# A change to a kernel

A Trainium2 kernel in raw Bass. Each change is traced through the code before it is run; then its result is given, and at the end why.

## The inputs

From the reference program:

~~~python
D_MODEL = 1024
BATCH = 1
SEQ = 512
DEPTH = 1
CTX_LEN = 256
GRID_W = 64
NORM_EPS = 1e-6
A_GROUPS = 8
A_WIDTH = 1024
A_GW = A_WIDTH // A_GROUPS
A_CHUNK = 128
B_HEADS = 8
B_HEAD_DIM = 128
B_WIDTH = B_HEADS * B_HEAD_DIM
B_CHUNK = 64
SHORT_CONV = 3
D_FF = 2816
FFN_CONV = 3
OFF_K = 0
OFF_V = OFF_K + B_WIDTH
OFF_BA = OFF_V + B_WIDTH
OFF_Q = OFF_BA + 4 * B_HEADS
OFF_Z = OFF_Q + B_WIDTH
OFF_U = OFF_Z + B_WIDTH
OFF_AV = OFF_U + A_WIDTH
OFF_GA = OFF_AV + A_WIDTH
OFF_GB = OFF_GA + D_MODEL
IN_COLS = OFF_GB + D_MODEL
STATE_COLS = OFF_Q
_first_inputs = first_inputs
_narrow_inputs = first_inputs
DEPTH_2 = 2
HEAD_DIM = 64
NA_HEADS = 8
NA_WIDTH = NA_HEADS * HEAD_DIM
WIN_R = 8
WIN_C = 16
GQA_Q_HEADS = 8
GQA_KV_HEADS = 2
GQA_GROUP = GQA_Q_HEADS // GQA_KV_HEADS
GQA_WIDTH = GQA_Q_HEADS * HEAD_DIM
GQA_KV_WIDTH = GQA_KV_HEADS * HEAD_DIM
Q_BLOCK = 128
ROPE_THETA = 10000.0
ROT_AXIS = HEAD_DIM // 2
EPS = 1e-6
KV_COLS = 2 * NA_WIDTH + 2 * GQA_KV_WIDTH
def setup_inputs(seed=0):
    out = dict(first_inputs(seed))
    for name, value in second_inputs(seed + 1).items():
        if name != "x":
            out[name + "_2"] = value
    return out
def setup_inputs(seed=0):
    import zlib
    import numpy as np
    out = dict(_drawn_inputs(seed))
    spreads = {}
    factors = {'ctx_2': 8.0,
     'b_ada_2': 8.0,
     'norm_g_2': 8.0,
     'q_norm_a_2': 8.0,
     'k_norm_a_2': 8.0,
     'q_norm_b_2': 8.0,
     'k_norm_b_2': 8.0,
     'rpb_2': 8.0}
    for name, (base, spread) in spreads.items():
        noise = np.random.default_rng([zlib.crc32(name.encode()), seed]).standard_normal(out[name].shape)
        drawn = base * np.exp(spread * noise) if base else spread * noise
        out[name] = jnp.asarray(drawn.astype(out[name].dtype))
    for name, factor in factors.items():
        out[name] = (out[name] * factor).astype(out[name].dtype)
    return out
~~~

## The kernel

This version passes the check below. Parts that the changes do not touch are left out, as marked.

~~~python
from contextlib import ExitStack
import concourse.bass as bass
import numpy as np
from concourse import mybir
F32 = mybir.dt.float32
ACT = mybir.ActivationFunctionType
ALU = mybir.AluOpType
AX_X = mybir.AxisListType.X
P = 128
D = 1024
KT = D // P
SEQ, CTX = 512, 256
TOK = SEQ + CTX
XC, CC = SEQ // P, CTX // P
CH = XC + CC
HEADS = 8
LEVELS = 6
HP = P // 2
FF = 2816
FT = FF // P
GRID_W = 64
NAW = 512
HD = 64
PAIRS = 4
ROWS = SEQ // GRID_W
NEAR = 256
NEAR_ORDER = (0, 3, 1, 2)
NEAR_AT = (0, 64, 192, 256)
NEAR_TABLE = (0, 1, 1, 2)
EPS = 1e-6
RING = 4
SLOT = 1024
NEG = -1e30
FREE = 1
CTX_HEADS = (0, 1, 2, 3, 12)
START = {"G": 2, "u": 4, "xo": 4, "xd": 4, "b2_z": 4, "b2_xo": 8}
STREAMED = (0, 1, 2, 4)
SUMS = {0: KT + 1, 1: 2 * KT + 2, 2: 3 * KT + 4, 4: 4 * KT + 5}
PRODUCTS = {1: 0, 2: KT, 4: 3 * KT}
T_PRE = 0
T_HEAD = T_PRE + 16
T_VA = T_HEAD + 4 * HEADS
T_U = T_VA + 8
T_MERGE = T_U + 8
T_OUT = T_MERGE + 32
T_UP = T_OUT + 8
T_DOWN = T_UP + 2 * FT
T_B2 = T_DOWN + 24
L_VA, L_QK, L_BQK, L_VB, L_Z, L_MERGE, L_OUT, L_ALL = 0, 4, 12, 17, 18, 26, 50, 58
T_ALL = T_B2 + 2 * L_ALL
MOD_RING = 4
B_GATE1, B_NORM2, B_ADA, B_ALL = 0, 8, 32, 80
VEC = {}
# ... lines 54 to 59 left out
NV = _n
CON1 = {}
_n = 0
for _name, _w in (("level", LEVELS * 2 * HP), ("id64", HP), ("tri", 2 * P), ("sel", 16), ("sum4", 32)):
    CON1[_name] = _n
# ... lines 65 to 72 left out
def build(nc, a_stream, a_vecs, a_ident, a_con1, a_con2, a_x, a_ctx, a_ctx2, a_wba, a_lnrows, a_ws, a_bs, a_bias,
          a_mods, a_conds, a_out):
    ctx = ExitStack()
    with ctx:
        arena = ctx.enter_context(nc.sbuf_tensor("arena", [P, 53000], F32))
        psum = ctx.enter_context(nc.psum_tensor("psum", [P, 8, 512], F32))
        sems = {}
        def s(name):
            if name not in sems:
                sems[name] = ctx.enter_context(nc.semaphore(name))
            return sems[name]
        class Region:
            def __init__(self, start, end):
                self.at, self.end = start, end
            def take(self, *shape):
                n = 1
                for d in shape:
                    n *= d
                v = arena[:, self.at:self.at + n]
                self.at += n
                assert self.at <= self.end, (self.at, self.end)
                if len(shape) == 2:
                    v = v.rearrange("p (a b) -> p a b", a=shape[0])
                elif len(shape) == 3:
                    v = v.rearrange("p (a b c) -> p a b c", a=shape[0], b=shape[1])
                return v
        def flat2(v):
            return v.rearrange("p a b -> p (a b)")
        keep = Region(0, 53000)
        vecs = keep.take(NV)
        ident = keep.take(P)
        ones = keep.take(P)
        ring = keep.take(RING, SLOT)
        X = keep.take(KT, TOK)
        H = keep.take(KT, TOK)
# ... lines 108 to 115 left out
        HERE = keep.at
        b1 = Region(HERE, 53000)
        OB = b1.take(HEADS, SEQ)
        U = b1.take(8, SEQ)
        VA = b1.take(XC, D)
        hp = Region(HERE + HEADS * SEQ, 53000)
        con1 = hp.take(NC1)
        gA = hp.take(4, CH, 2 * HEADS)
        gcT = hp.take(TOK)
        cbk, cbv, cbq = hp.take(TOK), hp.take(TOK), hp.take(SEQ)
        hp_sk = hp.at
        sk, sq, sv = hp.take(TOK), hp.take(SEQ), hp.take(TOK)
        sqk, sqq = hp.take(TOK), hp.take(SEQ)
        kT, qT = hp.take(TOK), hp.take(SEQ)
        ktok, vtok = hp.take(CH, P), hp.take(CH, P)
        gm = hp.take(TOK)
        sc = hp.take(4, CH, 2)
        eR = hp.take(2, TOK)
        E = hp.take(12, P)
        M_at = hp.at
        M = hp.take(12, HP)
        Mo = hp.take(CH, HP)
        A = hp.take(12, HP)
# ... lines 139 to 144 left out
        QKE = skv.rearrange("p (a b) -> p a b", a=2)
        qg = hp.take(2, SEQ)
        S_AT = hp.at
        S = hp.take(2, 6, P)
# ... lines 149 to 157 left out
        gt = arena[:, M_at:M_at + 12 * CH * 16].rearrange("p (a c n) -> p a c n", a=12, c=CH)
# ... lines 159 to 166 left out
        MG = VA.rearrange("p a (b c) -> p (a b) c", c=SEQ)
# ... lines 168 to 173 left out
        G = fp.take(FT, SEQ)
# ... lines 175 to 181 left out
        KA = sp2.take(PAIRS, TOK)
        ATT = sp2.take(2 * PAIRS, TOK)
        KB = sp2.take(TOK)
# ... lines 185 to 190 left out
        PT = sp2.take(2, 3 * SEQ)
# ... lines 192 to 200 left out
        KQ = arena[:, kq_at:kq_at + 12 * TOK].rearrange("p (a b) -> p a b", b=TOK)
        bqk = [ATT[:, PAIRS + j:PAIRS + j + 1, :] if j < 4 else KB[:, None, :] for j in range(5)]
        def vec(name, j=0, n=1):
            return vecs[:, VEC[name] + j:VEC[name] + j + n]
        def vecd(name, j):
            return vecs[:, bass.ds(VEC[name] + j, 1)]
# ... lines 207 to 209 left out
        tri = con1[:, CON1["tri"]:CON1["tri"] + 2 * P].rearrange("p (d c) -> p d c", d=2)
        def flat(ap):
            return ap.rearrange("p a b -> p (a b)")
        def coff(c):
            return c * P
        def tile_of(d, c):
            return 4 * d + c if c < XC else 2 * XC + 2 * d + (c - XC)
        def side(h):
            return slice(HP * h, HP * h + HP)
        LB = (2, 4, 3)
        def walk(d):
            return [4, 5, 0, 1, 2, 3] if d == 0 else [5, 4, 3, 2, 1, 0]
# ... lines 222 to 225 left out
        def units(l):
            blocks = [(0, b) for b in range(XC)], [(0, b) for b in NEAR_ORDER]
            return [(p, q, b) for p in range(2 * PAIRS) for q, b in blocks[p < PAIRS] + ([(1, 0)] if l == 0 else [])]
        def last(x):
            p, q, b = x
            return q or b == (NEAR_ORDER[-1] if p < PAIRS else XC - 1)
        def unit_base(l):
            return 0 if l == 0 else len(units(0))
        def far(x):
            return x[0] >= PAIRS and not x[1]
        def far_before(l, u):
            return PAIRS * XC * l + sum(1 for x in units(l)[:u] if far(x))
        def tx_before(l, u):
            return sum(1 + far(x) for x in (units(0) if l else []) + units(l)[:u])
        def att_before(l, p):
            return 2 * p if l == 0 else 4 * PAIRS + p
        def biased(p, q):
            return p < PAIRS and not q
        def half(a):
            return slice(HD * a, HD * a + HD)
        UNIT = 3 * SEQ
        def score_banks(l, u):
            near = PAIRS * (XC + 1 - l)
            at = 2 * ((u - near) % 3) if u < near else 3 * ((u - near) % 2)
            return flat(psum[:, at:at + 3 if u >= near else at + 2, :])
        def stat(u, a, b2=None):
            return 4 * (u % 2) + (a if b2 is None else CC * a + b2)
        def score_at(a):
            return (SEQ + CTX) * a
        def chunk_at(a, c):
            return 2 * SEQ * a + c * P if c < XC else SEQ + CTX * a + (c - XC) * P
        def slot2(j):
            return 2 * (j % 4), 2 * (j % 4) + 1
        block = ctx.enter_context(nc.Block())
        @block.sync
        def _(sp):
            for t in range(RING):
                sp.dma_start(ring[:, t, :], a_stream[t]).then_inc(s(f"ring{t}"), 16)
            with sp.Fori(1, T_ALL // RING) as i:
                for t in range(RING):
                    sp.wait_ge(s("used"), RING * i + t - (RING - 1))
                    sp.dma_start(ring[:, t, :], a_stream[RING * i + t]).then_inc(s(f"ring{t}"), 16)
            sp.wait_ge(s("b2_xo"), 3 * KT + 8)
            sp.dma_start(a_out, X[:, :, 0:SEQ]).then_inc(s("stored"), 16)
            sp.wait_ge(s("stored"), 16)
        def weights(pe, t, i=None, per=0):
            if i is None:
                pe.wait_ge(s(f"ring{t % RING}"), 16 * (t // RING + 1))
            else:
                pe.wait_ge(s(f"ring{t % RING}"), 16 * (t // RING + 1) + (16 * per // RING) * i)
            return ring[:, t % RING, :]
        @block.tensor
        def _(pe):
            def mm(out, lhsT, rhs, start=True, stop=True):
                return pe.matmul(out, lhsT, rhs, start=start, stop=stop, skip_group_check=True)
            def product(t, rhs, bank, ctx_bank=None, i=None, per=0, kt=KT, k0=0, first=True, last=True,
                        ready=None):
                w = weights(pe, t, i, per)
                for k in range(kt):
                    if ready is not None:
                        pe.wait_ge(s(ready[0]), ready[1] + k + 1)
                    wk = w[:, k * P:(k + 1) * P]
                    m = mm(psum[:, bank, 0:SEQ], wk, rhs[:, k0 + k, 0:SEQ], first and k == 0, last and k == kt - 1)
                    if ctx_bank is not None:
                        m = mm(psum[:, ctx_bank, 0:CTX], wk, rhs[:, k0 + k, SEQ:TOK], k == 0, k == kt - 1)
                m.then_inc(s("used"), 1)
            def norm_sums(n, banks, wide):
                if n in STREAMED:
                    pe.wait_ge(s("sqsum"), SUMS[n])
                    m = mm(psum[:, banks[0], 0:SEQ], ones, sqb[:, 1, 0:SEQ])
                    if wide:
                        m = mm(psum[:, banks[1], 0:CTX], ones, sqb[:, 1, SEQ:TOK])
                    m.then_inc(s("nsum"), 1)
            def steps(t, ks, bank, ctx_bank, i):
                w = weights(pe, t + 4 * i)
                for k in ks:
                    wk = w[:, k * P:(k + 1) * P]
                    m = mm(psum[:, bank, 0:SEQ], wk, H[:, k, 0:SEQ], k == 0, k == KT - 1)
                    if ctx_bank is not None:
                        m = mm(psum[:, ctx_bank, 0:CTX], wk, H[:, k, SEQ:TOK], k == 0, k == KT - 1)
                if k == KT - 1:
                    m.then_inc(s("used"), 1)
            pe.wait_ge(s("ones"), 2)
            pe.wait_ge(s("cond"), 2)
            for t in range(16):
# ... lines 311 to 343 left out
            for d in range(2):
                mm(psum[:, 3, 192 + 48 * d:240 + 48 * d], tri[:, d, :], gt[:, 0, :, 8 * d:8 * d + 8])
            mm(psum[:, 3, 288:384], ones, flat(gt[:, 0])).then_inc(s("gcum"), 1)
            steps(T_HEAD + 1, range(0, 1), 4, None, 0)
            pe.wait_ge(s("gc"), 2)
            for c in range(CH):
                for r in (0, 32):
                    m = mm(psum[r:r + 16, 2 if c >= XC else 5, (c % 4) * P:(c % 4 + 1) * P], gt[:, 1, c, :], ident)
            m.then_inc(s("gcum"), 1)
            steps(T_HEAD + 1, range(1, KT), 4, None, 0)
            pe.wait_ge(s("gates"), 1)
            pe.wait_ge(s("Tz"), 5)
            def next_k(n, i):
                if i == HEADS - 1:
                    return
                k, part = divmod(n, 2)
                wk = weights(pe, T_HEAD + 4 * (i + 1))[:, k * P:(k + 1) * P]
                if part:
                    m = mm(psum[:, 1, 0:CTX], wk, H[:, k, SEQ:TOK], k == 0, k == KT - 1)
                else:
                    m = mm(psum[:, 0, 0:SEQ], wk, H[:, k, 0:SEQ], k == 0, k == KT - 1)
                if n == 2 * KT - 1:
                    m.then_inc(s("used"), 1)
            def gate_piece(n, i):
                k, part = divmod(n, 2)
                wk = weights(pe, T_HEAD + 4 * i + 3)[:, k * P:(k + 1) * P]
                m = mm(psum[:, 7, CTX * part:CTX * part + CTX], wk, H[:, k, CTX * part:CTX * part + CTX],
                       n == 0, k == KT - 1)
                if n == 2 * KT - 1:
                    m.then_inc(s("used"), 1)
            def decay_rows(i, d, hi):
                r = slice(32 * d, 32 * d + 16)
                if hi:
                    return mm(psum[:, 3, CTX * d:CTX * d + CTX], ones[r, :], gm[r, SEQ:TOK])
                return mm(psum[:, 2 + 3 * d, :], ones[r, :], gm[r, 0:SEQ])
            def out_sum(i):
                pe.wait_ge(s("osq"), i + 1)
                mm(psum[:, 4, :], ones, osq).then_inc(s("osum"), 1)
            for i in range(HEADS):
                pe.wait_ge(s("gm"), i + 1)
                for d in range(2):
                    decay_rows(i, d, False).then_inc(s("R"), 1)
                decay_rows(i, 0, True).then_inc(s("R"), 1)
                if i:
                    out_sum(i - 1)
                pe.wait_ge(s("R"), 4 * i + 3)
                decay_rows(i, 1, True).then_inc(s("R"), 1)
                if i:
                    pe.wait_ge(s("oln"), i)
                    steps(T_HEAD + 1, range(KT), 4, None, i)
                if i == 0:
                    steps(T_HEAD + 2, range(0, 5), 6, 7, i)
                pe.wait_ge(s("squares"), 2 * i + 1)
                mm(psum[:, 0, :], ones, sqk[:, 0:SEQ])
                mm(psum[:, 1, 0:CTX], ones, sqk[:, SEQ:TOK]).then_inc(s("ssum"), 1)
                if i:
                    pe.wait_ge(s("ob"), i + FREE)
                    steps(T_HEAD + 2, range(0, 5), 6, 7, i)
                pe.wait_ge(s("kq"), 2 * i + 1)
                for c in range(CH):
                    kc = kT[:, coff(c):coff(c) + P]
                    m = mm(psum[:, c // 4, (c % 4) * P:(c % 4 + 1) * P], kc, kc)
                m.then_inc(s("kk"), 1)
                pe.wait_ge(s("E"), 3 * i + 3)
                for c in range(XC):
                    pe.transpose(psum[:, 5, c * P:(c + 1) * P], kT[:, coff(c):coff(c) + P], ident)
                for c in range(CC):
                    m = pe.transpose(psum[:, 3, c * P:(c + 1) * P], kT[:, coff(XC + c):coff(XC + c) + P], ident)
                m.then_inc(s("ktr"), 1)
                pe.wait_ge(s("squares"), 2 * i + 2)
                mm(psum[:, 4, :], ones, sqq[:, 0:SEQ]).then_inc(s("ssum"), 1)
                steps(T_HEAD + 2, range(5, KT), 6, 7, i)
                pe.wait_ge(s("ln"), 2 * i + 2)
# ... lines 417 to 570 left out
            def attention(l):
                us, g = units(l), unit_base(l)
                def scores(u):
# ... lines 574 to 581 left out
                    def part(a, at, to, lo, hi):
                        K = KA[half(a), p, lo:hi] if p < PAIRS else KB[half(a), lo:hi]
                        return mm(out[:, to:to + hi - lo], ATT[half(a), p, at:at + P], K)
# ... lines 585 to 603 left out
                    def turn(at):
                        return pe.transpose(out[:, at:at + P], Pr[:, u % 2, at:at + P], ident)
# ... lines 606 to 626 left out
                    def weight(a, c):
                        cols = slice(p * P + HD * a, p * P + HD * a + HD)
                        if not near or c >= XC:
                            return VAt[:, c, cols] if p < PAIRS else VBt[:, c, half(a)]
                        j = NEAR_AT[b] // P + c
                        return VAs[:, j, cols] if b in (1, 2) else VAt[:, j, cols]
                    def prob_at(a, c, b2):
                        if q:
                            return SEQ * a + CTX * b2 + (c - XC) * P
                        if near:
                            return SEQ * a + (c if c < XC else c - XC + NEAR // P) * P
                        return chunk_at(a, c)
# ... lines 639 to 662 left out
            for l in range(2):
                wide = l == 0
                T0 = T_B2 + L_ALL * l
                L = f"{l}"
# ... lines 667 to 678 left out
                def rotate(r):
                    pe.wait_ge(s("b2_qk"), 13 * l + 8 + r + 1 + FREE)
                    if r:
                        pe.wait_ge(s("b2_rs"), 5 * l + r)
                    rhs = ATT[:, PAIRS + r, 0:SEQ] if r < 4 else KB[:, 0:SEQ]
                    mm(psum[:, 6, :], rotT, rhs).then_inc(s("b2_rot"), 1)
                def head_sum(n):
                    pe.wait_ge(s("b2_hsq"), 13 * l + n + 1)
                    pe.wait_ge(s("b2_hrn"), 13 * l + n + FREE)
                    m = mm(psum[:, 4, :], halfones, hsq[:, n % 2, 0:SEQ])
                    if wide or n in CTX_HEADS:
                        m = mm(psum[:, 5, 0:CTX], halfones, hsq[:, n % 2, SEQ:TOK])
                    m.then_inc(s("b2_hsum"), 1)
# ... lines 692 to 751 left out
        def _(act):
# ... lines 753 to 757 left out
            def norm_root(n, banks, wide, eps=vec("eps"), ctx_eps=vec("eps"), to=rnorm):
                act.preload_act_table_set("natural_log_exp_and_others")
                act.wait_ge(s("nsum"), n + 1)
                m = f(to[:, 0:SEQ], psum[:, banks[0], :], ACT.Ln, bias=eps, scale=1.0 / D)
                if wide:
                    m = f(to[:, SEQ:TOK], psum[:, banks[1], 0:CTX], ACT.Ln, bias=ctx_eps, scale=1.0 / D)
                m.then_inc(s("nln"), 1)
                act.wait_ge(s("nln"), n + 1)
                w = TOK if wide else SEQ
                f(to[:, 0:w], to[:, 0:w], ACT.Exp, scale=-0.5).then_inc(s("rnorm"), 1)
            def norm_shift(h0, parts, shift):
                for k in range(KT):
                    act.wait_ge(s("Hs"), h0 + k + 1)
                    for (a, b, j) in parts:
                        m = f(H[:, k, a:b], H[:, k, a:b], ACT.Identity, bias=shift[:, k, j:j + 1])
                    m.then_inc(s("H"), 1)
# ... lines 774 to 776 left out
            act.wait_ge(s("vecs"), 16)
            f(flat(gt[:, 2])[:, 0:16], vec("cond", 0, 16), ACT.Tanh, scale=0.5).then_inc(s("condt"), 1)
            act.wait_ge(s("x_in"), 32)
            for k in range(KT):
# ... lines 781 to 785 left out
            act.wait_ge(s("front"), 2)
            f(ba_rows[:, 0:SEQ], psum[:, 5, :], ACT.Copy).then_inc(s("front_rows"), 1)
            act.wait_ge(s("front"), 3)
            ba = psum[:, 3, 0:192].rearrange("p (c n) -> p c n", c=CH)
# ... lines 790 to 792 left out
            act.wait_ge(s("gab"), 1)
            f(gt[:, 6], gt[:, 5], ACT.Exp, scale=-1.0).then_inc(s("gab"), 1)
            f(vec("alog", 0, 16), vec("alog", 0, 16), ACT.Exp).then_inc(s("gab"), 1)
            act.wait_ge(s("gs"), 1)
            f(gt[:, 8], gt[:, 7], ACT.Ln).then_inc(s("gln"), 1)
            act.wait_ge(s("gs"), 10)
            f(gt[:, 4], gt[:, 3], ACT.Ln).then_inc(s("gln"), 1)
            act.wait_ge(s("gc"), 2)
            f(gt[:, 9], gt[:, 1], ACT.Exp).then_inc(s("gex"), 1)
            f(gt[:, 10], gt[:, 11], ACT.Exp).then_inc(s("gex"), 1)
            act.wait_ge(s("gcum"), 2)
            act.wait_ge(s("Tz"), 5)
            for r in (0, 32):
                f(gcT[r:r + 16, 0:SEQ], psum[r:r + 16, 5, :], ACT.Copy)
                f(gcT[r:r + 16, SEQ:TOK], psum[r:r + 16, 2, 0:CTX], ACT.Copy).then_inc(s("gcTs"), 1)
            for i in range(HEADS):
                def centre(j, cb, bank, cbank, vj):
                    act.wait_ge(s("used"), T_HEAD + 4 * i + j + 1)
                    w1 = vecd("conv", 24 + 8 * vj + i)
                    m = f(cb[:, 0:SEQ], psum[:, bank, :], ACT.Copy, scale=w1)
                    if cbank is not None:
                        m = f(cb[:, SEQ:TOK], psum[:, cbank, 0:CTX], ACT.Copy, scale=w1)
                    m.then_inc(s("centre"), 1)
                def half_silu(j, dst, cb):
                    act.wait_ge(s("conv"), 3 * i + j + 1)
                    f(dst, cb, ACT.Tanh, scale=0.5).then_inc(s("tanh"), 1)
                centre(0, cbk, 0, 1, 0)
                act.wait_ge(s("R"), 4 * i + 4)
                f(eR[:, 0, 0:SEQ], psum[:, 2, :], ACT.Exp)
                f(eR[:, 1, 0:SEQ], psum[:, 5, :], ACT.Exp)
                f(eR[:, :, SEQ:TOK], psum[:, 3, :].rearrange("p (d c) -> p d c", d=2), ACT.Exp).then_inc(s("eR"), 1)
                half_silu(0, sk, cbk)
                act.wait_ge(s("silu"), 4 * i + 1)
                f(sqk, sk, ACT.Square).then_inc(s("squares"), 1)
                for g in range(3):
                    act.wait_ge(s("Et"), 3 * i + g + 1)
                    Eg = flat(E[:, 4 * g:4 * g + 4, :])
                    f(Eg, Eg, ACT.Exp).then_inc(s("E"), 1)
                    if g == 0:
                        act.wait_ge(s("ob"), i + FREE)
                        centre(1, cbq, 4, None, 2)
# ... lines 834 to 838 left out
                act.wait_ge(s("ln"), 2 * i + 1)
                f(sqk, sqk, ACT.Exp, scale=-0.5).then_inc(s("rn"), 1)
                act.wait_ge(s("silu"), 4 * i + 2)
                f(sqq, sq, ACT.Square).then_inc(s("squares"), 1)
                act.wait_ge(s("ssum"), 2 * i + 2)
                f(sqq, psum[:, 4, :], ACT.Ln, bias=vec("eps", 1)).then_inc(s("ln"), 1)
                act.wait_ge(s("ln"), 2 * i + 2)
                f(sqq, sqq, ACT.Exp, scale=-0.5, bias=vec("eps", 2)).then_inc(s("rn"), 1)
                centre(2, cbv, 6, 7, 1)
                for l in range(1, LEVELS):
                    for g in range(3):
                        act.wait_ge(s("W"), 36 * i + 6 * l + 2 * g + 2)
                        f(flat(Wt[:, 4 * g:4 * g + 4, :]), psum[:, LB[g], 0:CTX], ACT.Copy).then_inc(s("Wt"), 1)
                    if l == 2:
                        half_silu(2, sv, cbv)
# ... lines 854 to 858 left out
                for q, (c0, n) in enumerate(((0, XC), (XC, CC))):
                    act.wait_ge(s("Wx"), 4 * i + 2 * q + 2)
                    f(flat(Wo[:, c0:c0 + n, :]), psum[:, 1 + 2 * q, 0:n * HP], ACT.Copy).then_inc(s("Wo"), 1)
                for q, (c0, n) in enumerate(((0, XC), (XC, CC))):
                    act.wait_ge(s("Tx"), 4 * i + 2 * q + 2)
# ... lines 864 to 866 left out
                for n in range(CH):
# ... lines 868 to 873 left out
                    for d in range(2):
                        c = walk(d)[n]
                        if c < XC:
                            f(Vn[:, d, c, :], psum[:, 3 + 2 * d, 0:P], ACT.Copy).then_inc(s("Vc"), 1)
                act.wait_ge(s("used"), T_HEAD + 4 * i + 4)
                f(z2, psum[:, 7, :], ACT.Tanh, scale=0.5).then_inc(s("tanh"), 1)
# ... lines 880 to 884 left out
                act.wait_ge(s("oln"), i + 1)
                f(orn, orn, ACT.Exp, scale=-0.5, bias=vec("eps", 3)).then_inc(s("orn"), 1)
            act.wait_ge(s("ob"), HEADS + FREE)
            act.dma_start(X[:, :, SEQ:TOK], a_ctx2).then_inc(s("b2load"), 16)
            act.dma_start(lnrows, a_lnrows.to_broadcast([P, 2, D])).then_inc(s("mixload"), 16)
            act.dma_start(wsT, a_ws).then_inc(s("mixload"), 16)
            act.dma_start(bsr[0:1], a_bs).then_inc(s("mixload"), 32)
            act.dma_start(cb, a_conds.to_broadcast([P, 3, D])).then_inc(s("mixload"), 16)
            act.wait_ge(s("mixload"), 16 * 5)
            f(flat2(cbt), flat2(cb), ACT.Tanh, scale=0.5).then_inc(s("condt"), 1)
# ... lines 895 to 952 left out
                def evict(u):
                    for a in range(1 + far(us[u])):
                        act.wait_ge(s("at_tx"), tx_before(l, u) + a + 1)
                        if g + u >= 2:
                            act.wait_ge(s("at_pv"), 2 * (g + u - 1))
                        at = 2 * SEQ * a
                        f(PT[:, u % 2, at:at + SEQ], score_banks(l, u)[:, at:at + SEQ], ACT.Copy)\
                            .then_inc(s("at_ptx"), 1)
# ... lines 961 to 973 left out
                def copy_sums(u):
                    p, q, b = us[u]
                    act.wait_ge(s("at_rs"), 2 * (g + u + 1))
                    act.wait_ge(s("at_att"), att_before(l, p) + q)
                    w = CTX if q else SEQ
                    f(rsum[:, 0:w], psum[:, 7, 0:w], ACT.Copy).then_inc(s("at_rc"), 1)
# ... lines 980 to 986 left out
            for l in range(2):
# ... lines 988 to 990 left out
                L = f"{l}"
# ... lines 992 to 1026 left out
        def _(dve):
# ... lines 1028 to 1033 left out
            def bc2(v, n):
                return v[:, :, None].to_broadcast([P, n, 2])
            def gain_times_scale(n, gain, scale):
                stt(gmod, scale, 1.0, bc2(gain, KT), ALU.add, ALU.mult).then_inc(s("gmod"), 1)
                dve.wait_ge(s("gmod"), n + 1)
            def squares_begin(n):
                if n:
                    dve.wait_ge(s("rnorm"), n)
                dve.memset(sqb[:, 1, :], 0.0).then_inc(s("sqsum"), 1)
            def squares_add(n, k, w):
                at = SUMS[n] - KT
                xk = X[:, bass.ds(k, 1), 0:w]
                dve.wait_ge(s("sqsum"), k + at)
                tt(sqb[:, 0:1, 0:w], xk, xk, ALU.mult).then_inc(s("sq"), 1)
                dve.wait_ge(s("sq"), k + PRODUCTS[n] + 1)
                tt(sqb[:, 1:2, 0:w], sqb[:, 1:2, 0:w], sqb[:, 0:1, 0:w], ALU.add).then_inc(s("sqsum"), 1)
            def squares_twice(k):
                at, done = SUMS[2] - KT, PRODUCTS[2]
                xk, x2, gain = X[:, bass.ds(k, 1), 0:SEQ], sqb[:, 0, 0:SEQ], fgain[:, bass.ds(k, 1)]
                dve.wait_ge(s("sqsum"), k + at)
                dve.wait_ge(s("sq"), 2 * k + done)
                tt(x2[:, None, :], xk, xk, ALU.mult).then_inc(s("sq"), 1)
                dve.wait_ge(s("sq"), 2 * k + done + 1)
                stt(sqb[:, 1, 0:SEQ], x2, gain, sqb[:, 1, 0:SEQ], ALU.mult, ALU.add).then_inc(s("sqsum"), 1)
                tt(plain_sum, plain_sum, x2, ALU.add).then_inc(s("sq"), 1)
            def norm_scale(n, parts):
                dve.wait_ge(s("rnorm"), n + 1)
                for k in range(KT):
                    for (a, b, j) in parts:
                        h, x, r = H[:, k, a:b], X[:, k, a:b], rnorm[:, a:b]
                        if n >= 2 and not a:
                            h = h.rearrange("p (c r) -> p c r", r=ROWS)
                            x, r = (v.rearrange("p (r c) -> p c r", r=ROWS) for v in (x, r))
                        m = stt(h, x, gmod[:, k, j:j + 1], r, ALU.mult, ALU.mult)
                    m.then_inc(s("Hs"), 1)
            dve.memset(modT[:, 16:48, 1:2], 0.0)
            dve.memset(condp, 0.0).then_inc(s("ones"), 1)
            dve.memset(ones, 1.0).then_inc(s("ones"), 1)
            dve.wait_ge(s("condt"), 1)
            dve.wait_ge(s("ones"), 2)
            cnd = condp[:, :, 0:2]
            stt(cnd, flat(gt[:, 2])[:, 0:16].rearrange("p (k c) -> p k c", c=2), 1.0,
                vec("cond", 0, 16).rearrange("p (k c) -> p k c", c=2), ALU.add, ALU.mult).then_inc(s("cond"), 1)
            dve.wait_ge(s("cond"), 1)
            ts(cnd, cnd, 0.5, None, ALU.mult).then_inc(s("cond"), 1)
            squares_begin(0)
            for k in range(KT):
# ... lines 1081 to 1100 left out
            dve.wait_ge(s("gab"), 3)
            ts(gt[:, 7], gt[:, 6], 1.0, None, ALU.add).then_inc(s("gs"), 1)
            dve.wait_ge(s("gs"), 1)
            ts(gt[:, 9], gt[:, 7], -1.0, 6e-8, ALU.add, ALU.max).then_inc(s("gs"), 1)
            dve.wait_ge(s("gs"), 2)
            dve.reciprocal(gt[:, 10], gt[:, 9]).then_inc(s("gs"), 1)
# ... lines 1107 to 1119 left out
            dve.wait_ge(s("gs"), 9)
            ts(gt[:, 0], gt[:, 0], -128.0, None, ALU.max).then_inc(s("g"), 1)
            ts(gt[:, 3], gA[:, 0], 1e-30, None, ALU.max).then_inc(s("gs"), 1)
            dve.wait_ge(s("gcum"), 1)
            dve.tensor_copy(gt[:, 1, :, 0:8], psum[:, 3, 192:240].rearrange("p (c n) -> p c n", c=CH))
# ... lines 1125 to 1129 left out
            tt(gt[:, 11], psum[:, 3, 288:384].rearrange("p (c n) -> p c n", c=CH), gt[:, 1], ALU.subtract)\
                .then_inc(s("gc"), 1)
            dve.wait_ge(s("gex"), 2)
            ts(gA[:, 2], gt[:, 9], -1.0, None, ALU.mult)
            tt(gA[:, 3], gA[:, 0], gt[:, 10], ALU.mult).then_inc(s("gates"), 1)
            dve.wait_ge(s("gates"), 1)
            dve.wait_ge(s("gcTs"), 2)
            gAf = gA.rearrange("p k c n -> p (k c n)").rearrange("p (m h) -> p m h", h=HEADS)
            def head_decays(i):
                ts(gm[0:48, :], gcT[0:48, :], con1[0:48, bass.ds(CON1["sel"] + i, 1)], None, ALU.mult).then_inc(s("gm"), 1)
            head_decays(0)
            for i in range(HEADS):
                def outer_taps(j, cb, bank, cbank, at, vj):
                    w0, w2 = vecd("conv", 8 * vj + i), vecd("conv", 48 + 8 * vj + i)
                    parts = [(psum[:, bank, :], cb[:, 0:SEQ], SEQ)]
                    if cbank is not None:
                        parts.append((psum[:, cbank, 0:CTX], cb[:, SEQ:TOK], CTX))
                    dve.wait_ge(s("centre"), 3 * i + j + 1)
                    for p, c, n in parts:
                        stt(c[:, 1:n], p[:, 0:n - 1], w0, c[:, 1:n], ALU.mult, ALU.add).then_inc(s("tap"), 1)
                    dve.wait_ge(s("tap"), 5 * i + at + len(parts))
                    for p, c, n in parts:
                        m = stt(c[:, 0:n - 1], p[:, 1:n], w2, c[:, 0:n - 1], ALU.mult, ALU.add)
                    m.then_inc(s("conv"), 1)
                def silu(j, dst, src):
                    dve.wait_ge(s("tanh"), 4 * i + j + 1)
                    stt(dst, dst, 1.0, src, ALU.add, ALU.mult).then_inc(s("silu"), 1)
                dve.tensor_copy(sc.rearrange("p k c d -> p (k c d)")[:, :, None], gAf[:, :, bass.ds(i, 1)])\
                    .then_inc(s("scal"), 1)
                dve.wait_ge(s("scal"), i + 1)
                outer_taps(0, cbk, 0, 1, 0, 0)
                silu(0, sk, cbk)
                dve.wait_ge(s("eR"), i + 1)
                for g, bank in enumerate((2, 5, 3)):
                    for t in range(4):
                        d, c = (g, t) if g < 2 else (t // 2, XC + t % 2)
                        m = ts(E[:, 4 * g + t, :], psum[:, bank, t * P:(t + 1) * P], sc[:, 1, c, d:d + 1], 0.0,
                               ALU.add, ALU.min)
                    m.then_inc(s("Et"), 1)
                outer_taps(1, cbq, 4, None, 2, 2)
                silu(1, sq, cbq)
                dve.wait_ge(s("rn"), 2 * i + 1)
                tt(kT, sk, sqk, ALU.mult).then_inc(s("kq"), 1)
                dve.wait_ge(s("kk"), i + 1)
# ... lines 1174 to 1189 left out
                dve.wait_ge(s("ktr"), i + 1)
                dve.tensor_copy(flat(ktok[:, XC:CH, :]), psum[:, 3, 0:CTX]).then_inc(s("ktok"), 1)
                identb = id64[:, None, :].to_broadcast([P, 4, HP])
                for l in range(LEVELS):
# ... lines 1194 to 1222 left out
                    elif l == 3:
                        dve.tensor_copy(flat(ktok[:, 0:XC, :]), psum[:, 5, :]).then_inc(s("ktok"), 1)
                        dve.wait_ge(s("qk"), i + 1)
                        for d in range(2):
                            tt(QKE[:, d, :], psum[:, 1, :], flat(E[:, 4 * d:4 * d + 4, :]), ALU.mult)\
                                .then_inc(s("qke"), 1)
                    elif l == 5:
                        for d in range(2):
                            dve.wait_ge(s("kq"), 2 * i + 2)
                            tt(qg[:, d, :], qT, eR[:, d, 0:SEQ], ALU.mult).then_inc(s("qg"), 1)
                    elif l == 4:
                        head_decays(i + 1)
                for q, (c0, n) in enumerate(((0, XC), (XC, CC))):
                    dve.wait_ge(s("Tx"), 4 * i + 2 * q + 2)
                    ts(Tm[side(0), tile_of(0, c0):tile_of(0, c0) + n, side(1)],
                       psum[side(0), 1 + 2 * q, 0:n * HP].rearrange("p (a b) -> p a b", a=n), -1.0, None, ALU.mult)\
                        .then_inc(s("T0"), 1)
                for n in range(CH):
# ... lines 1241 to 1264 left out
            def mod_block(b, dst, conds, i=None, per=0):
                ready = 16 * (b // MOD_RING + 1)
                dve.wait_ge(s(f"mring{b % MOD_RING}"), ready if i is None else ready + (16 * per // MOD_RING) * i)
                slot = mring[:, b % MOD_RING, :]
                if len(conds) == 2:
                    dve.wait_ge(s("mod_used"), b - 1 if i is None else b - 1 + per * i)
                for x, c in conds:
                    m = stt(mjunk[:, b % 2, :] if x < len(conds) - 1 else slot, slot, 0.5, cb[:, c, :],
                            ALU.mult, ALU.mult, accum_out=dst(x))
                m.then_inc(s("mod_used"), 1)
            def add_bias(n_blocks, dst, name, at, n, w):
                dve.wait_ge(s("mod_used"), n_blocks)
                tt(dst[:, at:at + n, 0:w], dst[:, at:at + n, 0:w], vec(name, at, n)[:, :, None].to_broadcast([P, n, w]),
                   ALU.add).then_inc(s("biased"), 1)
# ... lines 1279 to 1284 left out
            dve.wait_ge(s("vm"), 1)
            ts(vst[:, 1, :], vst[:, 0, :], -1.0 / D, None, ALU.mult).then_inc(s("vmean"), 1)
            dve.wait_ge(s("vroot"), 2)
            dve.wait_ge(s("mixload"), 16 * 5)
# ... lines 1289 to 1373 left out
            def last_norm(k):
                if k == 0:
                    dve.wait_ge(s("rnorm"), 4)
                stt(X[:, k, 0:SEQ], X[:, k, 0:SEQ], vec("final", k), plain_root, ALU.mult, ALU.mult).then_inc(s("xf"), 1)
            def head_raw(l, n, dst):
                b = 2 * (n % 2)
                dve.wait_ge(s("used"), T_B2 + L_ALL * l + L_QK + n + 1)
                m = dve.tensor_copy(dst[..., 0:SEQ], psum[:, b:b + 1, :])
                if l == 0 or n in CTX_HEADS:
                    m = dve.tensor_copy(dst[..., SEQ:TOK], psum[:, b + 1:b + 2, 0:CTX])
                m.then_inc(s("b2_raw"), 1)
            def head_scale(l, n, dst):
                w = TOK if l == 0 or n in CTX_HEADS else SEQ
                dve.wait_ge(s("b2_hex"), 13 * l + n + 1)
                dve.wait_ge(s("b2_raw"), 13 * l + n + 1 + FREE)
                stt(dst[..., 0:w], dst[..., 0:w], vec("qk_gain", 4 * l + (n // 4 if n < 12 else 3)),
                    hrn[:, n % 2, None, 0:w], ALU.mult, ALU.mult).then_inc(s("b2_qk"), 1)
# ... lines 1391 to 1416 left out
                def evict(u):
                    dve.wait_ge(s("at_tc"), g + u + 1)
                    if g + u >= 2:
                        dve.wait_ge(s("at_pv"), 2 * (g + u - 1))
                    dve.tensor_copy(PT[:, u % 2, SEQ:2 * SEQ], score_banks(l, u)[:, SEQ:2 * SEQ]).then_inc(s("at_ptc"), 1)
                def recip(u):
                    o, n = stat(u, 0), 4 if us[u][1] else 2
                    dve.wait_ge(s("at_P"), 2 * (g + u) + 2)
                    dve.reciprocal(st[:, 2, o:o + n], st[:, 1, o:o + n]).then_inc(s("at_ri"), 1)
                def to_att(u):
                    p, q, b = us[u]
                    dve.wait_ge(s("at_rc"), att_before(l, p) + q + 1)
                    w, at = (CTX, SEQ) if q else (SEQ, 0)
                    stt(ATT[:, p, at:at + w], psum[:, 6, 0:w], 0.5, rsum[:, 0:w], ALU.mult, ALU.mult)\
                        .then_inc(s("at_att"), 1)
# ... lines 1432 to 1439 left out
            for l in range(2):
                wide = l == 0
                T0 = T_B2 + L_ALL * l
                L = f"{l}"
# ... lines 1444 to 1451 left out
                for j in range(2):
                    g = vec("qk_gain", 4 * l + 1 + j)
                    ts(g, g, -HD ** -0.5, None, ALU.mult).then_inc(s("b2_gain"), 1)
                dve.wait_ge(s("b2_gain"), 2 * l + 2)
                blocks = [KQ[:, n:n + 1, :] if n < 8 else bqk[n - 8] for n in range(13)]
# ... lines 1457 to 1487 left out
                with dve.Fori(0, 2) as i:
                    for j in range(4):
# ... lines 1490 to 1501 left out
                        tt(MG2[:, n, 0:w_], ma2[:, 0:1, 0:w_], ma2[:, 1:2, 0:w_], ALU.add).then_inc(s("b2_mg"), 1)
                ts(gate, adaT[:, 24 * l + 16:24 * l + 24, :], 0.5, None, ALU.mult).then_inc(s("gate"), 1)
                dve.wait_ge(s("gate"), 5 + l)
                if l == 0:
# ... lines 1506 to 1522 left out
                            squares_add(4, 4 * i + j, TOK)
        @block.gpsimd
        def _(pool):
            pool.dma_start(ident, a_ident).then_inc(s("small"), 16)
            pool.dma_start(wba, a_wba).then_inc(s("small"), 16)
            pool.dma_start(con1, a_con1).then_inc(s("small"), 16)
            pool.memset(gcT[0:64, :], 0.0).then_inc(s("Tz"), 1)
            for g in range(3):
                for d in ((0,), (1,), (0, 1))[g]:
                    t0 = 4 * g if g < 2 else 8 + 2 * d
                    pool.memset(Tm[side(1 - d), t0:t0 + (4 if g < 2 else 2), side(d)], 0.0).then_inc(s("Tz"), 1)
            for i in range(HEADS):
                for d in range(2):
                    pool.wait_ge(s("E"), 3 * i + d + 1)
                    Ed = E[:, 4 * d:4 * d + 4, :]
                    pool.tensor_tensor(Ed, Ed, tri[:, d, None, :].to_broadcast([P, 4, P]), ALU.mult).then_inc(s("Em"), 1)
                for l in range(LEVELS):
                    for g in range(3):
                        pool.wait_ge(s("M"), 3 * i + g + 1)
                        if l:
                            pool.wait_ge(s("W"), 36 * i + 6 * (l - 1) + 2 * g + 2)
                        if l == 1:
                            pool.wait_ge(s("TU"), 18 * i + g + 1)
                        if g < 2:
                            pool.tensor_tensor(A[:, 4 * g:4 * g + 4, :], M[:, 4 * g:4 * g + 4, :],
                                               level[:, l, g, None, :].to_broadcast([P, 4, HP]), ALU.mult)\
                                .then_inc(s("A"), 1)
                        else:
                            a4 = A[:, 8:12, :].rearrange("p (d c) n -> p d c n", d=2)
                            m4 = M[:, 8:12, :].rearrange("p (d c) n -> p d c n", d=2)
                            pool.tensor_tensor(a4, m4, level[:, l, :, None, :].to_broadcast([P, 2, 2, HP]),
                                               ALU.mult).then_inc(s("A"), 1)
            pool.wait_ge(s("ob"), HEADS + FREE)
            for t in range(MOD_RING):
                pool.dma_start(mring[:, t, :], a_mods[t]).then_inc(s(f"mring{t}"), 16)
            with pool.Fori(1, B_ALL // MOD_RING) as i:
                for t in range(MOD_RING):
                    pool.wait_ge(s("mod_used"), MOD_RING * i + t - (MOD_RING - 1))
                    pool.dma_start(mring[:, t, :], a_mods[MOD_RING * i + t]).then_inc(s(f"mring{t}"), 16)
            for l in range(2):
                us, g = units(l), unit_base(l)
                def load_tables(p):
                    for a in range(2):
                        pool.dma_start(table[:, 2 * (p % 2) + a, :], a_bias[l, 2 * p + a])\
                            .then_inc(s(f"at_table{p % 2}"), 16)
                pool.wait_ge(s("b2_qk"), 13 * l + 1 + FREE)
                def negate_tables(p):
                    pool.wait_ge(s(f"at_table{p % 2}"), 32 * (p // 2 + 1) + 32 * (PAIRS // 2) * l)
                    t = flat(table[:, 2 * (p % 2):2 * (p % 2) + 2, :])
                    pool.tensor_scalar(t, t, -1.0, None, ALU.mult).then_inc(s("at_neg"), 1)
                load_tables(0)
                load_tables(1)
                negate_tables(0)
                negate_tables(1)
                pool.wait_ge(s("b2_va"), CH * l + XC)
                pool.dma_start(VAs[0:HP], VAt[HP:P, 0:3, :]).then_inc(s("at_vs"), 16)
                pool.dma_start(VAs[HP:P], VAt[0:HP, 1:4, :]).then_inc(s("at_vs"), 16)
                for u in range(len(us)):
                    p, q, b = us[u]
                    if 1 <= p < PAIRS - 1 and (q, b) == (0, 0):
                        pool.wait_ge(s("at_mx"), 2 * (g + u - (1 if l == 0 else 0)))
                        load_tables(p + 1)
                    if 1 <= p < PAIRS - 1 and (q, b) == (0, 1):
                        negate_tables(p + 1)
def fm(v):
    return np.ascontiguousarray(v.reshape(-1, P, v.shape[-1]).transpose(1, 0, 2))
def cols(v):
    return v.reshape(-1, P).T
def wblocks(w):
    k, n = w.shape
    return w.reshape(k // P, P, n // P, P).transpose(2, 1, 0, 3).reshape(n // P, P, k)
def wide_blocks(w):
    return w.reshape(4, 2, P, w.shape[1]).transpose(0, 2, 1, 3).reshape(4, P, 2 * w.shape[1])
# ... lines 1596 to 1623 left out
def pack_mods(a):
    return np.concatenate([a["w_mod"][0][:, 2048:], a["w_ada_2"][0], a["w_ada_2"][1]], axis=1).T.reshape(B_ALL, P, D)
def pair_heads(w, axis):
    order = [h * HD + np.arange(HD) for j in range(PAIRS) for h in (j, PAIRS + j)]
    return np.take(w, np.concatenate(order), axis=axis)
def pack_layer(a, l, z):
    sizes = (512, 512, 128, 128, 512, 512, 512, 512, 1024, 1024)
    cuts = np.cumsum(sizes)[:-1]
    ak, av, bk, bv, aq, bq, az, bz, ga, gb = np.split(a["w_in_2"][l], cuts, axis=1)
    bq, bz = pair_heads(bq, 1), pair_heads(bz, 1)
    woa, wob = wblocks(a["w_o_a_2"][l]), wblocks(pair_heads(a["w_o_b_2"][l], 0))
    ga, gb, wo = wblocks(ga), wblocks(gb), wblocks(a["w_out_2"][l])
    out = [*wide_blocks(av), *wblocks(ak), *wblocks(aq), *wblocks(bq), *wblocks(bk), *wblocks(bv),
           *wblocks(az), *wblocks(bz)]
    for n in range(KT):
        out += [ga[n], gb[n], np.concatenate([woa[n], wob[n]], axis=1)]
    return out + list(wo)
def position_bias(rpb):
    p, j = np.arange(P), np.arange(NEAR)
    out = np.empty((rpb.shape[0], P, 3, NEAR), np.float32)
    for n, b in enumerate((0, 1, 3)):
        c, r = (16 * b + p // ROWS)[:, None], (p % ROWS)[:, None]
        kc, kr = (NEAR_AT[b] // ROWS + j // ROWS)[None], (j % ROWS)[None]
        start = np.clip(c - 8, 0, GRID_W - 16)
        inside = (kc >= start) & (kc < start + 16)
        got = rpb[:, kr - r + 7, np.clip(kc - c + 15, 0, 30)]
        out[:, :, n] = np.where(inside[None], got, np.float32(NEG))
    return out.reshape(rpb.shape[0], P, 3 * NEAR)
# ... lines 1652 to 1654 left out
    con1 = np.zeros((P, NC1), np.float32)
# ... lines 1656 to 1682 left out
def pack_vecs(a):
# ... lines 1684 to 1686 left out
    parts = {
# ... lines 1688 to 1694 left out
        "qk_gain": np.stack([np.tile(a[n][l], 2) for l in range(2)
# ... lines 1696 to 1699 left out
def kernel(**inputs):
# ... lines 1701 to 1703 left out
    con1, con2 = constants()
# ... lines 1705 to 1714 left out
    args = [nc.dram_tensor("in_" + n, v.shape, F32, kind="ExternalInput").ap() for n, v in arrays.items()]
    out = nc.dram_tensor("out", (P, KT, SEQ), F32, kind="ExternalOutput").ap()
# ... lines 1717 to 1720 left out
~~~

## The check

Each version is built for the chip and then run in the instruction-level simulator with its race detector on. The run must end, and the outputs must be finite and agree with the reference within bounds. A version can fail by a data race, a semaphore race, a deadlock, NaN or inf, wrong values, a read of memory that it has not written, or a refusal by the build. The simulator fills memory that was never written with NaN and refuses most reads of bytes that still belong to an earlier tile.

## Change 1, to the kernel above

~~~diff
--- before.py
+++ after.py
@@ -76,6 +76,7 @@
     with ctx:
         arena = ctx.enter_context(nc.sbuf_tensor("arena", [P, 53000], F32))
         psum = ctx.enter_context(nc.psum_tensor("psum", [P, 8, 512], F32))
+        gc_rows = nc.dram_tensor("gc_rows", (2 * HEADS, TOK), F32).ap()
         sems = {}
         def s(name):
             if name not in sems:
@@ -128,7 +129,7 @@
         sqk, sqq = hp.take(TOK), hp.take(SEQ)
         kT, qT = hp.take(TOK), hp.take(SEQ)
         ktok, vtok = hp.take(CH, P), hp.take(CH, P)
-        gm = hp.take(TOK)
+        decay = hp.take(4, TOK)
         sc = hp.take(4, CH, 2)
         eR = hp.take(2, TOK)
         E = hp.take(12, P)
@@ -254,6 +255,8 @@
             return (SEQ + CTX) * a
         def chunk_at(a, c):
             return 2 * SEQ * a + c * P if c < XC else SEQ + CTX * a + (c - XC) * P
+        def decays(i):
+            return flat(decay[:, 2 * (i % 2):2 * (i % 2) + 2, :])
         def slot2(j):
             return 2 * (j % 4), 2 * (j % 4) + 1
         block = ctx.enter_context(nc.Block())
@@ -347,12 +350,11 @@
             steps(T_HEAD + 1, range(0, 1), 4, None, 0)
             pe.wait_ge(s("gc"), 2)
             for c in range(CH):
-                for r in (0, 32):
-                    m = mm(psum[r:r + 16, 2 if c >= XC else 5, (c % 4) * P:(c % 4 + 1) * P], gt[:, 1, c, :], ident)
+                m = mm(psum[0:16, 2 if c >= XC else 5, (c % 4) * P:(c % 4 + 1) * P], gt[:, 1, c, :], ident)
             m.then_inc(s("gcum"), 1)
             steps(T_HEAD + 1, range(1, KT), 4, None, 0)
             pe.wait_ge(s("gates"), 1)
-            pe.wait_ge(s("Tz"), 5)
+            pe.wait_ge(s("Tz"), 4)
             def next_k(n, i):
                 if i == HEADS - 1:
                     return
@@ -371,23 +373,12 @@
                        n == 0, k == KT - 1)
                 if n == 2 * KT - 1:
                     m.then_inc(s("used"), 1)
-            def decay_rows(i, d, hi):
-                r = slice(32 * d, 32 * d + 16)
-                if hi:
-                    return mm(psum[:, 3, CTX * d:CTX * d + CTX], ones[r, :], gm[r, SEQ:TOK])
-                return mm(psum[:, 2 + 3 * d, :], ones[r, :], gm[r, 0:SEQ])
             def out_sum(i):
                 pe.wait_ge(s("osq"), i + 1)
                 mm(psum[:, 4, :], ones, osq).then_inc(s("osum"), 1)
             for i in range(HEADS):
-                pe.wait_ge(s("gm"), i + 1)
-                for d in range(2):
-                    decay_rows(i, d, False).then_inc(s("R"), 1)
-                decay_rows(i, 0, True).then_inc(s("R"), 1)
                 if i:
                     out_sum(i - 1)
-                pe.wait_ge(s("R"), 4 * i + 3)
-                decay_rows(i, 1, True).then_inc(s("R"), 1)
                 if i:
                     pe.wait_ge(s("oln"), i)
                     steps(T_HEAD + 1, range(KT), 4, None, i)
@@ -404,7 +395,6 @@
                     kc = kT[:, coff(c):coff(c) + P]
                     m = mm(psum[:, c // 4, (c % 4) * P:(c % 4 + 1) * P], kc, kc)
                 m.then_inc(s("kk"), 1)
-                pe.wait_ge(s("E"), 3 * i + 3)
                 for c in range(XC):
                     pe.transpose(psum[:, 5, c * P:(c + 1) * P], kT[:, coff(c):coff(c) + P], ident)
                 for c in range(CC):
@@ -801,10 +791,8 @@
             f(gt[:, 9], gt[:, 1], ACT.Exp).then_inc(s("gex"), 1)
             f(gt[:, 10], gt[:, 11], ACT.Exp).then_inc(s("gex"), 1)
             act.wait_ge(s("gcum"), 2)
-            act.wait_ge(s("Tz"), 5)
-            for r in (0, 32):
-                f(gcT[r:r + 16, 0:SEQ], psum[r:r + 16, 5, :], ACT.Copy)
-                f(gcT[r:r + 16, SEQ:TOK], psum[r:r + 16, 2, 0:CTX], ACT.Copy).then_inc(s("gcTs"), 1)
+            f(gcT[0:16, 0:SEQ], psum[0:16, 5, :], ACT.Copy)
+            f(gcT[0:16, SEQ:TOK], psum[0:16, 2, 0:CTX], ACT.Copy).then_inc(s("gcTs"), 1)
             for i in range(HEADS):
                 def centre(j, cb, bank, cbank, vj):
                     act.wait_ge(s("used"), T_HEAD + 4 * i + j + 1)
@@ -817,13 +805,11 @@
                     act.wait_ge(s("conv"), 3 * i + j + 1)
                     f(dst, cb, ACT.Tanh, scale=0.5).then_inc(s("tanh"), 1)
                 centre(0, cbk, 0, 1, 0)
-                act.wait_ge(s("R"), 4 * i + 4)
-                f(eR[:, 0, 0:SEQ], psum[:, 2, :], ACT.Exp)
-                f(eR[:, 1, 0:SEQ], psum[:, 5, :], ACT.Exp)
-                f(eR[:, :, SEQ:TOK], psum[:, 3, :].rearrange("p (d c) -> p d c", d=2), ACT.Exp).then_inc(s("eR"), 1)
                 half_silu(0, sk, cbk)
                 act.wait_ge(s("silu"), 4 * i + 1)
                 f(sqk, sk, ACT.Square).then_inc(s("squares"), 1)
+                act.wait_ge(s("R"), 32 * (i + 1))
+                f(flat(eR), decays(i), ACT.Exp).then_inc(s("eR"), 1)
                 for g in range(3):
                     act.wait_ge(s("Et"), 3 * i + g + 1)
                     Eg = flat(E[:, 4 * g:4 * g + 4, :])
@@ -1133,11 +1119,7 @@
             ts(gA[:, 2], gt[:, 9], -1.0, None, ALU.mult)
             tt(gA[:, 3], gA[:, 0], gt[:, 10], ALU.mult).then_inc(s("gates"), 1)
             dve.wait_ge(s("gates"), 1)
-            dve.wait_ge(s("gcTs"), 2)
             gAf = gA.rearrange("p k c n -> p (k c n)").rearrange("p (m h) -> p m h", h=HEADS)
-            def head_decays(i):
-                ts(gm[0:48, :], gcT[0:48, :], con1[0:48, bass.ds(CON1["sel"] + i, 1)], None, ALU.mult).then_inc(s("gm"), 1)
-            head_decays(0)
             for i in range(HEADS):
                 def outer_taps(j, cb, bank, cbank, at, vj):
                     w0, w2 = vecd("conv", 8 * vj + i), vecd("conv", 48 + 8 * vj + i)
@@ -1159,12 +1141,12 @@
                 dve.wait_ge(s("scal"), i + 1)
                 outer_taps(0, cbk, 0, 1, 0, 0)
                 silu(0, sk, cbk)
-                dve.wait_ge(s("eR"), i + 1)
-                for g, bank in enumerate((2, 5, 3)):
+                dve.wait_ge(s("R"), 32 * (i + 1))
+                for g in range(3):
                     for t in range(4):
                         d, c = (g, t) if g < 2 else (t // 2, XC + t % 2)
-                        m = ts(E[:, 4 * g + t, :], psum[:, bank, t * P:(t + 1) * P], sc[:, 1, c, d:d + 1], 0.0,
-                               ALU.add, ALU.min)
+                        m = ts(E[:, 4 * g + t, :], decay[:, 2 * (i % 2) + d, coff(c):coff(c) + P], sc[:, 1, c, d:d + 1],
+                               0.0, ALU.add, ALU.min)
                     m.then_inc(s("Et"), 1)
                 outer_taps(1, cbq, 4, None, 2, 2)
                 silu(1, sq, cbq)
@@ -1230,8 +1212,6 @@
                         for d in range(2):
                             dve.wait_ge(s("kq"), 2 * i + 2)
                             tt(qg[:, d, :], qT, eR[:, d, 0:SEQ], ALU.mult).then_inc(s("qg"), 1)
-                    elif l == 4:
-                        head_decays(i + 1)
                 for q, (c0, n) in enumerate(((0, XC), (XC, CC))):
                     dve.wait_ge(s("Tx"), 4 * i + 2 * q + 2)
                     ts(Tm[side(0), tile_of(0, c0):tile_of(0, c0) + n, side(1)],
@@ -1526,12 +1506,25 @@
             pool.dma_start(ident, a_ident).then_inc(s("small"), 16)
             pool.dma_start(wba, a_wba).then_inc(s("small"), 16)
             pool.dma_start(con1, a_con1).then_inc(s("small"), 16)
-            pool.memset(gcT[0:64, :], 0.0).then_inc(s("Tz"), 1)
             for g in range(3):
                 for d in ((0,), (1,), (0, 1))[g]:
                     t0 = 4 * g if g < 2 else 8 + 2 * d
                     pool.memset(Tm[side(1 - d), t0:t0 + (4 if g < 2 else 2), side(d)], 0.0).then_inc(s("Tz"), 1)
+            def load_decays(i):
+                if i >= 2:
+                    pool.wait_ge(s("Et"), 3 * (i - 2) + 3)
+                    pool.wait_ge(s("eR"), i - 1)
+                for d in range(2):
+                    row = HEADS * d + i
+                    pool.dma_start(decay[:, 2 * (i % 2) + d, :], gc_rows[row:row + 1, :].to_broadcast([P, TOK]))\
+                        .then_inc(s("R"), 16)
+            pool.wait_ge(s("gcTs"), 1)
+            pool.dma_start(gc_rows, gcT[0:16, :]).then_inc(s("gc_out"), 16)
+            pool.wait_ge(s("gc_out"), 16)
+            load_decays(0)
             for i in range(HEADS):
+                if i < HEADS - 1:
+                    load_decays(i + 1)
                 for d in range(2):
                     pool.wait_ge(s("E"), 3 * i + d + 1)
                     Ed = E[:, 4 * d:4 * d + 4, :]
~~~

### Trace

1. Hunks in order.
- Adds the DRAM tensor `gc_rows` (16 x 768).
- Replaces `gm` (768 words) with `decay` (4 x 768).
- Adds `decays(i)`, the slot pair `2*(i%2)`, `+1`.
- PE preamble: one 16-row product per chunk into banks 5 and 2, with the `Tz` target 5 -> 4.
- PE heads: `decay_rows`, the `gm` and `R` waits, and the wait on `E` before the transposes go away.
- ACT: one `gcTs` increment; `eR` becomes one Exp over `decays(i)` behind `R >= 32*(i+1)`.
- DVE: `head_decays` and the waits on `gcTs` and `eR` go away; the E inputs come from `decay` behind the same `R` target.
- Pool: the `gcT` memset is removed; it writes `gc_rows`, reads it back, and runs `load_decays` one head ahead.

2. `Tz` count. The remaining memsets are one for g=0, one for g=1 and two for g=2, so 4. PE waits for 4. ACT no longer waits on `Tz`, and no memset of `gcT` is left to order against its copies. This closes.

3. Rows. `gt[:, 1, c, :]` has 16 columns, filled as 8 per direction. The product with `ident` puts column n on partition n. ACT copies partitions 0:16: bank 5 to columns 0:512 and bank 2 to 512:768. The row read is `HEADS * d + i`: 0 and 8 for head 0, 3 and 11 for head 3, 7 and 15 for head 7. `decay[:, 2*(i%2)+d, coff(c):coff(c)+P]` has chunk 4 at column 512, where the context columns begin. `flat(eR)` and `decays(i)` are both [128, 1536], in d-then-token order. The values match the old broadcast, and the old gm rows 16:48 have no reader left.

4. DRAM round trip. The store waits for `gcTs >= 1`, whose increment is on the second ACT copy; ACT is strict FIFO, so the first copy is done too. Then `pool.wait_ge(s("gc_out"), 16)` stands before any load. The Trainium skill, in its DMA page, requires exactly a completion wait before a dependent DMA. Every row of `gc_rows` is written before it is read. Both DMAs are float32 without a cast, and a source may repeat through a broadcast.

5. Is a `decay` slot overwritten early? `load_decays(2)` waits `Et >= 3` and `eR >= 1`: the last E group of head 0 on DVE and head 0's Exp on ACT, both readers of slots 0 and 1. `load_decays(7)` waits `Et >= 18` and `eR >= 6`, the readers of head 5. This closes.

6. Can the pool wait for ever? On trip i it issues load i+1 behind `Et >= 3*(i-1)+3` and `eR >= i`, all produced by head i-1, whose loads were issued two trips earlier. Then it waits on `E` of head i, whose loads are already issued. Trip 7 loads nothing. The total on `R` is 8 * 32 = 256 and the last target is 256. No cycle appears.

7. Removed PE wait `E >= 3*i+3`. It kept the transposes into banks 5 and 3 from overwriting decay sums that DVE still read. Those sums no longer pass through PSUM. The earlier users of bank 5 are the ACT `Vn` copies of head i-1 and, for head 0, the `gcT` copies. PE has waited `kq >= 2*i+1`; DVE raises it after `rn >= 2*i+1`, and ACT raises that after those copies in FIFO order. For bank 3, the DVE reads of head i-1 stand before that same `kq` in DVE order. The wait is not missed on the printed lines.

8. Removed DVE wait on `eR`. The printed reader is `tt(qg[:, d, :], qT, eR[:, d, 0:SEQ], ...)`, behind `kq >= 2*i+2`. ACT issues the `eR` Exp before both `rn` increments of the head. The DVE line that raises the second `kq` is left out, but it needs `sqq` from the second `rn`. In the other direction, ACT overwrites `eR` after `silu >= 4*i+1`, which DVE raises after all of head i-1. This holds for the printed reader.

9. `R` itself. Each load adds 16 through a DMA completion, two per head, all on one semaphore:
`pool.dma_start(decay[:, 2 * (i % 2) + d, :], ...).then_inc(s("R"), 16)`.
The readers are `act.wait_ge(s("R"), 32 * (i + 1))` and `dve.wait_ge(s("R"), 32 * (i + 1))`. How many loads are in flight at the first target? Before the loop, `load_decays(0)` issues two DMAs. Trip 0 starts with `load_decays(1)`, where `if i >= 2` is false, so two more follow with no wait between. Four DMAs can raise `R` up to 64 while both readers wait for 32. The 32 can be head 0's 16 + 16, or 16 from head 0's d=0 and 16 from head 1's d=0, or partial counts from all four.

10. Does anything order head 0's completions before head 1's? Both pairs go out on the Pool queue. The Trainium skill's DMA page says that two DMAs on one engine or queue are not ordered in their writes, and that two in flight on one semaphore can fill each other's count, with stale data seen on the chip; it asks for one semaphore per in-flight slot. Here the two slot pairs share `R`, whereas the passing code splits `ring{t}`, `mring{t}` and `at_table{p % 2}` by slot.

11. Middle trip, i=3. Load 4 waits `Et >= 9` and `eR >= 3`, which shows head 2's loads were consumed. It says nothing about load 3, issued one trip earlier, so loads 3 and 4 can be in flight together. Target 128 for head 3 can be met from base 96 by increments of load 4. Only head 7 has no later load behind it. The ambiguity therefore stands in every head but the last.

12. Space. `decay` adds 2304 words, 9216 bytes per partition. The total of `hp` cannot be formed, since the values of `HERE` and `NV` and several takes are left out. Whether another view overlies `decay` is likewise not printed. The `assert` in `take` leaves some chance of a build refusal.

13. Weighing. Rows, DRAM ordering, slot reuse, PSUM reuse and the removed waits close on printed lines. The fault that does not close is the shared `R`: the wait for 32 at head 0 can be met by head 1's increments, with the stale read of `decay` as its consequence. It depends on no rare path, since all four DMAs are issued before anything is awaited. The forecast is that the detector reports a semaphore race at the first `R` wait. Next in rank come a data race on `decay` from the same cause, and a refusal for space.

Verdict before the run: it fails with a semaphore race (chance of passing: 15 in 100).

### Result

The version failed with a semaphore race.

~~~text
SemaphoreRace: DVE (I-12610) waits for semaphore $213 R >= 32, which can be met by Pool (I-16408) (incremented it to 16), Pool (I-16409) (incremented it to 32) and also by Pool (I-16410) (incremented it to 48), Pool (I-16411) (incremented it to 64): on hardware the wait may pass after either.
~~~

## Trying a fix

Step 9 found it: the target 32 on `R` belongs to head 0, whose two loads are I-16408 and I-16409, while I-16410 and I-16411 are head 1's loads, reaching 64. Each slot pair needs its own semaphore, counted per reuse, for both the DVE and ACT readers.

~~~diff
--- before.py
+++ after.py
@@ -809,5 +809,5 @@
                 act.wait_ge(s("silu"), 4 * i + 1)
                 f(sqk, sk, ACT.Square).then_inc(s("squares"), 1)
-                act.wait_ge(s("R"), 32 * (i + 1))
+                act.wait_ge(s(f"R{i % 2}"), 32 * (i // 2 + 1))
                 f(flat(eR), decays(i), ACT.Exp).then_inc(s("eR"), 1)
                 for g in range(3):
@@ -1142,5 +1142,5 @@
                 outer_taps(0, cbk, 0, 1, 0, 0)
                 silu(0, sk, cbk)
-                dve.wait_ge(s("R"), 32 * (i + 1))
+                dve.wait_ge(s(f"R{i % 2}"), 32 * (i // 2 + 1))
                 for g in range(3):
                     for t in range(4):
@@ -1518,5 +1518,5 @@
                     row = HEADS * d + i
                     pool.dma_start(decay[:, 2 * (i % 2) + d, :], gc_rows[row:row + 1, :].to_broadcast([P, TOK]))\
-                        .then_inc(s("R"), 16)
+                        .then_inc(s(f"R{i % 2}"), 16)
             pool.wait_ge(s("gcTs"), 1)
             pool.dma_start(gc_rows, gcT[0:16, :]).then_inc(s("gc_out"), 16)
~~~

Each target now counts every increment issued so far on its semaphore: 32, 64, 96, 128. The next pair on that slot starts behind `Et` and `eR` of the old head, so after both waits. One more semaphore is used, out of a budget not printed in full. Left-out readers of `E`, `eR` or PSUM that leaned on the removed waits are the main remaining risk. Chance of passing: 80 in 100.

The patched version failed with a data race.

~~~text
RaceCondition: Serialization hazard (Pool instruction with Q7 core 0 writing SBUF partitions 64-79 then Pool instruction with Q7 core 4 writing SBUF partitions 64-79): the earlier instruction is Pool instruction #10 and engine Pool is only synchronized with Pool instructions through #4 when the current instruction issues; two Q7 cores both reading, or both writing, the same 16 SBUF partitions at the same time can corrupt data and hang the Pool engine (seen on trn2 hardware). Make the Pool engine wait for the earlier instruction's completion before it issues the current one.
Earlier instruction:
I-16403 :  PL Memset out=[dt.float32@arena_set+3437951:[[53000, 64], [128, 2], [1, 64]]] mode=Const constant=0  update:S[Tz]++1
Current instruction:
[cut]
~~~

### A second try, on top of the first

The `R` race is gone; a fault it hid now shows. I-16403 is the `Tm` memset for g=2, d=0: start partition 64, [128, 2], so its Q7 core 0 writes 64-79. The current instruction is cut; core 4 on 64-79 fits a full 128-partition one, likely the first `Ed` product. Before change 1, ACT waited `Tz >= 5`, and PE waited it before `decay_rows` raised `R`, so `E` came after all memsets. Change 1 removed the ACT wait and moved `R` to Pool. The PE wait for 4 stands, but head 0's first `E` no longer passes through it. Pool must have its four memsets complete before that product. Its own wait `Tz >= 4`, ahead of the `gc_rows` store, supplies this and also puts the loads, and so every `R0` and `R1` reader, behind them.

~~~diff
--- before.py
+++ after.py
@@ -1519,4 +1519,5 @@
                     pool.dma_start(decay[:, 2 * (i % 2) + d, :], gc_rows[row:row + 1, :].to_broadcast([P, TOK]))\
                         .then_inc(s(f"R{i % 2}"), 16)
+            pool.wait_ge(s("Tz"), 4)
             pool.wait_ge(s("gcTs"), 1)
             pool.dma_start(gc_rows, gcT[0:16, :]).then_inc(s("gc_out"), 16)
~~~

Exactly four memsets raise `Tz`, all issued earlier on Pool and waiting for nothing, so the target is reached without a deadlock or an ambiguous count. Every later Pool compute instruction then follows their completion. Later products on `E` and `A` span all partitions and keep the same core split. What remains is a left-out reader that leaned on another removed wait, such as one on `E`, `eR` or `gm`. Chance of passing: 84 in 100.

The patched version passed the check.

The run confirms both repairs together; neither was tested alone as passing, and the patched version was not run on a chip. They cure the faults. All of change 1's decay path stays. The new wait also holds the `gc_rows` store behind the memsets; ACT's wait, retargeted to 4, was another place. "Pool must have its four memsets complete before that product" is too wide: only the two with d=0 start at partition 64 and clash with it. "Each slot pair needs its own semaphore" in the first try is stricter than the rule: a Pool wait for each pair's completion before it issues the next pair would also have made the counts on one `R` safe.

## Why change 1 failed

The deciding rule is the message's: different increments can meet one wait. The Trainium skill's DMA page supports it, with stale data seen on trn2 when two DMAs in flight shared a semaphore, so a chip could read stale `decay`. The old `R` was raised by TensorE matmuls, which complete in program order, and `gm` held back the next head.

The second fault has its own rule, stated in its message: two Q7 cores must not both read, or both write, the same 16 partitions at once. Cores are counted from the operand's start partition, so a memset starting at 64 and a full-height product assign those partitions to different cores. The current instruction is cut from the message; that it is the first `Ed` product is inferred from the code, where that product is the first Pool compute instruction after the memsets. Issue order on Pool does not synchronise the cores, as the Trainium skill's GPSIMD page says. The waits for `Tz >= 5` had supplied the order through ACT and PE. This hazard is real on trn2.

The trace in hindsight. The forecast was right. Step 9 decided it, with steps 10 and 11 extending it to heads 0 to 6. The trace missed the second fault.

Step 2 is false in "This closes": the count of `Tz` does, but ACT's wait also stood, by way of `E`, between the memsets and Pool's own first product. Looking only for a memset of `gcT` overlooked that.

Step 7 is false in "The earlier users of bank 5 are the ACT `Vn` copies of head i-1": DVE also reads bank 5 there in `dve.tensor_copy(flat(ktok[:, 0:XC, :]), psum[:, 5, :])`. DVE's order before `kq` covers that read.

Step 13 is false in "the removed waits close on printed lines", for the same reason as step 2, and in "all four DMAs are issued before anything is awaited": Pool first awaits `gcTs` and `gc_out`; only among the four loads is there no wait.

Steps 7, 8 and 12 rested partly on left-out lines. The patched version also leaves the waits of steps 7 and 8 out and has the larger `decay`, which settles the space doubt for the build and the others for the simulator only.

To carry over. When loads for two buffer slots are prefetched by DMA, check whether a later slot's increments are ordered after the reader's wait on the earlier slot, or after the increments which that wait counts. If they are ordered after neither, add such an order or give each slot its own semaphore, with targets counted per slot. When a wait is removed, also trace which later instructions, on the producer's own engine too, were ordered through it.
